# A change to a kernel

A Trainium2 kernel in raw Bass. Each change is traced through the code before it is run; then its result is given, and at the end why.

## The inputs

From the reference program:

~~~python
D_MODEL = 1024
BATCH = 1
SEQ = 128
DEPTH = 2
DEC_BATCH = 1
DEC_SEQ = 512
PAST_LEN = 128
GRID_W = 64
HEAD_DIM = 64
A_HEADS = 6
A_KV = 2
A_GRP = A_HEADS // A_KV
C_HEADS = 6
C_KV = 2
C_GRP = C_HEADS // C_KV
B_GROUPS = 4
B_GROUP_CH = 64
B_WIDTH = B_GROUPS * B_GROUP_CH
A_Q = A_HEADS * HEAD_DIM
A_KVW = A_KV * HEAD_DIM
C_Q = C_HEADS * HEAD_DIM
C_KVW = C_KV * HEAD_DIM
N_BRANCH = 3
WINDOW = 128
BLOCK = 128
CHUNK = 128
N_EXPERTS = 16
EXPERT_FF = 1024
CAP_FACTOR = 2
ROPE_THETA = 10000.0
ROPE_FREQS = HEAD_DIM // 4
EPS = 1e-6
SPLIT_SIZES = (A_Q, A_KVW, A_KVW, B_WIDTH, B_WIDTH, C_Q, C_KVW, C_KVW, N_BRANCH * D_MODEL)
SPLIT_IDX = tuple(int(i) for i in np.cumsum(SPLIT_SIZES)[:-1])
IN_WIDTH = sum(SPLIT_SIZES)
kernel_name = 'hybrid_diffusion_prefix_step'
_drawn_inputs = setup_inputs
def setup_inputs(seed: int = 0) -> dict:
    key = jax.random.key(seed)
    ks = iter(jax.random.split(key, 40))
    def nrm(shape, scale=1.0):
        return jax.random.normal(next(ks), shape, jnp.float32) * scale
    def gain(shape):
        return 1.0 + nrm(shape, 0.02)
    D, E, F = D_MODEL, N_EXPERTS, EXPERT_FF
    return {
        'x_prompt': nrm((BATCH, SEQ, D)),
        'x_sample': nrm((DEC_BATCH, DEC_SEQ, D)),
        'cache_a_k': nrm((DEC_BATCH, DEPTH, PAST_LEN, A_KV, HEAD_DIM)),
        'cache_a_v': nrm((DEC_BATCH, DEPTH, PAST_LEN, A_KV, HEAD_DIM)),
        'cache_c_k': nrm((DEC_BATCH, DEPTH, PAST_LEN, C_KV, HEAD_DIM)),
        'cache_c_v': nrm((DEC_BATCH, DEPTH, PAST_LEN, C_KV, HEAD_DIM)),
        'c': nrm((DEC_BATCH, D)),
        'c_ctx': nrm((D,)),
        'norm1_g': gain((DEPTH, D)),
        'w_mod': nrm((DEPTH, D, 6 * D), 0.5 * D ** -0.5),
        'b_mod': nrm((DEPTH, 6 * D), 0.01),
        'w_in': nrm((DEPTH, D, IN_WIDTH), D ** -0.5),
        'a_q_norm': gain((DEPTH, HEAD_DIM)),
        'a_k_norm': gain((DEPTH, HEAD_DIM)),
        'a_sink': nrm((DEPTH, A_HEADS), 0.5),
        'b_v_norm': gain((DEPTH, B_WIDTH)),
        'b_ws': nrm((DEPTH, B_GROUPS, CHUNK, CHUNK), CHUNK ** -0.5),
        'b_bs': gain((DEPTH, B_GROUPS, CHUNK)),
        'c_q_norm': gain((DEPTH, HEAD_DIM)),
        'c_k_norm': gain((DEPTH, HEAD_DIM)),
        'w_a_o': nrm((DEPTH, A_Q, D), A_Q ** -0.5),
        'w_b_o': nrm((DEPTH, B_WIDTH, D), B_WIDTH ** -0.5),
        'w_c_o': nrm((DEPTH, C_Q, D), C_Q ** -0.5),
        'w_out': nrm((DEPTH, D, D), D ** -0.5),
        'norm2_g': gain((DEPTH, D)),
        'w_router': nrm((DEPTH, D, E), D ** -0.5),
        'b_router': nrm((DEPTH, E), 0.01),
        'w_gate': nrm((DEPTH, E, D, F), D ** -0.5),
        'w_up': nrm((DEPTH, E, D, F), D ** -0.5),
        'w_down': nrm((DEPTH, E, F, D), F ** -0.5),
    }
def setup_inputs(seed=0):
    import zlib
    import numpy as np
    out = dict(_drawn_inputs(seed))
    spreads = {}
    factors = {'cache_a_k': 5.161,
     'cache_a_v': 4.39,
     'cache_c_k': 7.808,
     'cache_c_v': 7.114,
     'norm1_g': 2.931,
     'b_mod': 3.751,
     'a_q_norm': 8.0,
     'a_k_norm': 2.729,
     'a_sink': 8.0,
     'b_v_norm': 8.0,
     'b_bs': 8.0,
     'c_q_norm': 8.0,
     'c_k_norm': 2.906,
     'norm2_g': 6.106,
     'b_router': 8.0}
    for name, (base, spread) in spreads.items():
        noise = np.random.default_rng([zlib.crc32(name.encode()), seed]).standard_normal(out[name].shape)
        drawn = base * np.exp(spread * noise) if base else spread * noise
        out[name] = jnp.asarray(drawn.astype(out[name].dtype))
    for name, factor in factors.items():
        out[name] = (out[name] * factor).astype(out[name].dtype)
    return out
~~~

## The kernel

This version passes the check below. Parts that the changes do not touch are left out, as marked.

~~~python
from contextlib import ExitStack
import concourse.bass as bass
from concourse import mybir
D = 1024
KB = D // 128
NS = 4
NT = NS + 1
N = 128 * NT
DEPTH = 2
HD = 64
E = 16
CS, CP = 64, 16
CT = CS + CP
UB = 4
UNITS_E = 12 * E
AHEAD = 3
ERING = 5
FFC = 6
EPS = 1e-6
SCALE = HD ** -0.5
PARTS = [("gate", 0), ("up", 0)] + [p for e in range(E - 1) for p in (("gate", e + 1), ("down", e), ("up", e + 1))] + \
    [("down", E - 1)]
PART_NO = {p: i for i, p in enumerate(PARTS)}
TURNS_E = [("x", 0)] + [t for p in PARTS for t in ({"gate": [("x", 1)] if p[1] == 0 else [("h", p[1] - 1)],
                                                   "down": [("x", p[1] + 2)] if p[1] + 2 < E else [],
                                                   "up": []}[p[0]])] + [("h", E - 1)]
TURN_E = {t: i for i, t in enumerate(TURNS_E)}
TE = len(TURNS_E)
TURN_AT = {PART_NO[("gate", 0)]: ("x", 1)}
TURN_AT |= {PART_NO[("gate", e + 1)]: ("h", e) for e in range(E - 1)}
TURN_AT |= {PART_NO[("down", e)]: ("x", e + 2) for e in range(E - 2)}
QU, GV, WO = 7, 12, 4
WU = QU + GV + WO
NK = (2, 3, 3)
MC, MR = 8, 16
MODS = MC + MR
UNITS = 16
def unit(u):
    p, kv = divmod(u, 2)
    bi, item = divmod(p, 4)
    return 1 - bi, kv, item, 3 if item == 3 else 4, [4] if item == 3 else [0, 1, 2, 3, 5]
def span(u, b):
    br, kv, item, nt, blocks = unit(u)
    if item == 3 or br == 1 or b == 5:
        return 0, nt
    return max(b - 1, 0), min(b + 2, NS)
def score_steps(u):
    br, kv, item, nt, blocks = unit(u)
    return 1 if item == 3 else (5 if br else 4)
def weave(main, fill):
    out, k = [], 0
    for i, m in enumerate(main):
        out.append(m)
        while k < len(fill) and (k + 1) * len(main) <= (i + 1) * len(fill):
            out += fill[k]
            k += 1
    return out + [t for f in fill[k:] for t in f]
def attention(units):
    def first(u):
        return [("qt", u)] + [("s", u, i) for i in range(score_steps(u))]
    def second(u):
        blocks = unit(u)[4]
        out = []
        for i in range(len(blocks) + 1):
            if i < len(blocks):
                out.append(("st", u, blocks[i]))
            if i:
                out.append(("pv", u, blocks[i - 1]))
        return out
# ... lines 70 to 81 left out
def steps(l):
    mods = [(l, j) for j in range(MC, MODS)] + ([(l + 1, j) for j in range(MC)] if l + 1 < DEPTH else [])
    pending = []
    def mod():
        if pending:
            return [("ms", *pending.pop())]
        if mods:
            pending.append(mods.pop(0))
            return [("mp", *pending[0])]
        return []
    def part(wu, *parts):
        return [("w", wu, i) for i in parts] if wu < WU else []
# ... lines 94 to 203 left out
            s.append(("o", w, t))
            if t:
                s += part(QU + GV + w + 1, t - 1)
            if w == 0 and t:
                s += part(WU - 1, t - 1)
    for t in range(NT):
        for w in (2, 3):
            s.append(("o", w, t))
        s.append(("x1", t))
        if t >= 2:
            s.append(("h2", t - 2))
        if t >= 3:
            s.append(("rt", t - 3))
    s += [("h2", NT - 2), ("rt", NT - 3), ("h2", NT - 1), ("rt", NT - 2), ("rt", NT - 1)]
    assert not pending and not mods
    return s
STEPS = [steps(l) for l in range(DEPTH)]
ALL = [(l, *s) for l in range(DEPTH) for s in STEPS[l]]
def number(kinds):
    return {k: i for i, k in enumerate(k for k in ALL if k[1] in kinds)}
FG = number(("mp", "ms", "q", "g", "p", "o"))
def emptied_by_act(k):
    return k[1] in ("mp", "g", "q")
FA = {k: i for i, k in enumerate(k for k in FG if emptied_by_act(k))}
FD = {k: i for i, k in enumerate(k for k in FG if not emptied_by_act(k))}
FG_AT = list(FG)
TN = number(("ws", "kt", "qt", "mt", "nt", "sv", "ob"))
TN_AT = list(TN)
TA = {k: i for i, k in enumerate(k for k in TN if k[1] != "sv")}
TD = {k: i for i, k in enumerate(k for k in TN if k[1] in ("kt", "qt", "nt", "sv", "ob"))}
SN = number(("s",))
STN = number(("st",))
PVN = number(("pv",))
MO = number(("mp",))
MS_ROW = {k: i for i, k in enumerate(k for k in ALL if k[1] == "ms" and k[3] >= MC)}
GN = number(("g",))
PN = number(("p",))
MDN = number(("md",))
NSN = number(("ns",))
ON = number(("o",))
WN = number(("w",))
RN = number(("sq", "nr", "bn", "x1"))
def w_last(l, wu):
    if wu < QU:
        return FG[l, "q", wu, NT - 1]
    if wu < QU + GV:
        return FG[l, "g", wu - QU, 1, 1]
    return FG[l, "o", wu - QU - GV, NT - 1]
def w_slot(l, wu):
    return 2 if wu == WU - 1 else (l * (WU - 1) + wu) % 2
def w_before(l, wu):
    if wu == WU - 1:
        return FG[l, "p", GV - 1, 1, 1]
    if wu >= 2:
        return w_last(l, wu - 2)
    return w_last(l - 1, WU - 3 + wu) if l else None
def q_cols(u):
    return [("c", 0), ("c", 256), ("b", 256), ("b", 0), ("v", 0), ("a", 0), ("a", 256)][u]
EARLY = 5
def early(k):
    return k[0] == 0 and k[1] == "mp" and k[2] == 0 and k[3] < MC
MSLOT = [k for k in MO if not early(k)]
MSN = {k: i for i, k in enumerate(MSLOT)}
E_SLOT_N = [len(range(s, E * FFC, ERING)) for s in range(ERING)]
def w_part(k):
    return k[1] == "w" and k[3] == 0
def released(k):
    l, kind = k[:2]
# ... lines 272 to 282 left out
LOADS = [sorted([k for k in ALL if k[0] == l and (k[1] in ("mp", "wo") or w_part(k))] + [(l, "vgain")], key=released)
         for l in range(DEPTH)]
def build(nc, A, outs, scratch):
# ... lines 286 to 288 left out
    ALU = mybir.AluOpType
    ACT = mybir.ActivationFunctionType
    AX = mybir.AxisListType
# ... lines 292 to 294 left out
    with ctx:
        def sem(name):
            return ctx.enter_context(nc.semaphore(name))
        end = [(nc.sbuf_base + 31) // 32 * 32]
        def place(name, at, shape, dt=f32):
            t = nc.alloc_sbuf_tensor_at(name, shape, dt, offset=int(at))
            return t
        def small(name, shape, dt=f32):
            n = 4
            for d in shape[1:]:
                n *= d
            at = end[0]
            end[0] += (n + 31) // 32 * 32
            return place(name, at, shape, dt)
        ident = small("ident", [128, 128])
# ... lines 310 to 323 left out
        wr = small("wr", [128, KB, E])
# ... lines 325 to 341 left out
        K = 1024
        z_ring = end[0]
        z_hi = z_ring + 24 * K
        z_wo = z_hi + 16 * K
# ... lines 346 to 361 left out
        WR = [place(f"WR{i}", w_at[i], [128, KB, 256]) for i in range(3)]
        WL = [place(f"WL{i}", w_at[i], [128, KB, 256], f32r) for i in range(3)]
        WH = [place(f"WH{i}", (z_hi, z_hi + 8 * K, z_yc + 8 * K)[i], [128, KB, 256], f32r) for i in range(3)]
        MW = place("MW", z_ring + 16 * K, [128, KB, 256])
        MWE = place("MWE", z_ht, [128, EARLY, KB, 256])
        WOR = place("WOR", z_wo, [128, 2, 3, 256])
        WOL = place("WOL", z_wo, [128, 2, 3, 256], f32r)
        WOH = place("WOH", z_wo + 6 * K, [128, 2, 3, 256], f32r)
        HTH = place("HTH", z_ht, [128, KB, N], f32r)
        HTL = place("HTL", z_ht + 20 * K, [128, KB, N], f32r)
        MG = place("MG", z_mg, [128, KB, N])
        YB = place("YB", z_mg, [128, NT, 512])
        TB = place("TB", z_mg + 10 * K, [128, 2, 4, NT, HD])
        SQA = place("SQA", z_mg, [128, 2, 512])
        TMA = place("TMA", z_gs + 2560, [128, 512])
        YC = place("YC", z_yc, [128, NT, 512])
        YA = place("YA", z_ya, [128, NT, 512])
        OBH = place("OBH", z_ob, [128, 2, N], f32r)
        OBL = place("OBL", z_ob + 5 * K, [128, 2, N], f32r)
        OCH = place("OCH", z_oc, [128, 3, N], f32r)
        OCL = place("OCL", z_oc + 7680, [128, 3, N], f32r)
        OAH = place("OAH", z_yc, [128, 3, N], f32r)
        OAL = place("OAL", z_yc + 7680, [128, 3, N], f32r)
        VS = place("VS", z_vs, [128, 2, NT + 1, 2, HD + 1])
# ... lines 386 to 389 left out
        P = place("P", z_p, [128, 3, 512])
        NP = place("NP", z_np, [128, NS, 128])
        MX = place("MX", z_mt, [128, 2, NS, 66], f32r)
        GS = place("GS", z_gs, [128, 2, 320])
        GT = place("GT", z_gs + 2560, [128, 320])
        XS = [place(f"XS{i}", z_oc + 4 * K * i, [128, D]) for i in range(3)]
        XN = [place(f"XN{i}", z_oc + 12 * K + 4 * K * i, [128, D]) for i in range(2)]
        HM = [place(f"HM{i}", (z_oc + 20 * K, z_qs)[i], [128, D]) for i in range(2)]
        SQC = place("SQC", z_p, [128, 2, 512])
        TMC = place("TMC", z_p + 4 * K, [128, 512])
        JUNK = place("JUNK", z_p, [128, D])
        ROPE = place("ROPE", z_ks, [128, 2, NT, HD])
        GAIN = place("GAIN", z_ks + 2560, [128, 4, HD])
        WSR = place("WSR", z_ks + 4 * K, [128, 4, 128])
        WST = place("WST", z_oc + 8 * K, [128, 4, 128])
        VGAIN = place("VGAIN", z_oc + 10 * K, [128, 256])
        SQB = place("SQB", z_oc + 3 * K, [128, NT * 256])
        condrow = place("condrow", z_qs + 4 * K, [16, 128])
        maskf = place("maskf", z_qs + 5 * K, [128, 2, 128])
        ones = place("ones", z_qs + 6 * K, [128, 256])
        MTH = place("MTH", z_oc, [128, KB, N], f32r)
        MTL = place("MTL", z_oc + 20 * K, [128, KB, N], f32r)
        X1 = place("X1", z_oc + 40 * K, [128, NT, D])
        G16 = place("G16", z_ob + 6 * K, [16, 4, 128])
        B16 = place("B16", z_ob + 8 * K, [16, 4, 128])
        H2T = place("H2T", z_ht, [128, KB, N])
        XM = [place(f"XM{i}", z_ht + 20 * K + 4 * K * i, [128, D]) for i in range(2)]
        JUNK2 = place("JUNK2", z_ht + 28 * K, [128, D])
        G1 = place("G1", z_ht + 32 * K, [128, 2, D])
        UPD = place("UPD", z_wo, [128, 2, 256])
        M2 = place("M2", z_mg, [128, 2, 2, D])
        z_r = z_yc + 12 * K
        aff = place("aff", z_r, [128, NT, E])
        slots = place("slots", z_r + 512, [E, 2, CT])
        topv = place("topv", z_r + 1536, [48, CS])
        rmax = place("rmax", z_r + 1792, [128, NT])
        rsum = place("rsum", z_r + 1856, [128, NT])
        rrec = place("rrec", z_r + 1920, [128, NT])
        affT = place("affT", z_r + 2 * K, [48, 512])
        affT2 = place("affT2", z_r + 4 * K, [48, 512])
        e_at = [z_mg + 16 * K, z_ring, z_ring + 16 * K, z_ring + 32 * K, z_mg]
        ER = [place(f"ER{i}", e_at[i], [128, 4, D]) for i in range(ERING)]
        z_m = z_ring + 48 * K
# ... lines 433 to 442 left out
        ps = ctx.enter_context(nc.psum_tensor("ps", [128, 8, 512], f32))
# ... lines 444 to 453 left out
        PARS = 10
# ... lines 455 to 495 left out
        x_back = sem("x_back")
        rf_in = sem("rf_in")
        rf_ready = sem("rf_ready")
        g_saved = sem("g_saved")
        g1_in = sem("g1_in")
        m2_in = sem("m2_in")
        g2_in = sem("g2_in")
        x_ready = sem("x_ready")
        sq2_done = sem("sq2_done")
        xm_ready = sem("xm_ready")
        xm_saved = [sem(f"xm_saved{i}") for i in range(2)]
        x1_saved = sem("x1_saved")
        rt_done = sem("rt_done")
        lg_ready = sem("lg_ready")
        pe_ready = sem("pe_ready")
        aff_ready = sem("aff_ready")
        afft_done = sem("afft_done")
        slots_ready = sem("slots_ready")
        slott_done = sem("slott_done")
        idx_ready = sem("idx_ready")
        moe_init = sem("moe_init")
        xg_ready = [sem(f"xg_ready{b}") for b in range(2)]
        te_done = sem("te_done")
        te_hi = sem("te_hi")
        te_free = sem("te_free")
# ... lines 521 to 529 left out
        ADDED = [0, 16 * E, 16 * E + 32 * E]
        def rows_in(l, t):
            if l:
                return xs_d[128 * t:128 * t + 128]
            return A["x_sample"][0, 128 * t:128 * t + 128] if t < NS else A["x_prompt"][0]
        def rows_out(l, t):
            if l < DEPTH - 1:
                return xs_d[128 * t:128 * t + 128]
            return y_sample[0, 128 * t:128 * t + 128] if t < NS else y_prompt[0]
        def w_filled(eng, l, wu):
            n = l + 1 if wu == WU - 1 else (l * (WU - 1) + wu) // 2 + 1
            eng.wait_ge(w_in[w_slot(l, wu)], 16 * n)
        def w_free(eng, l, wu):
            b = w_before(l, wu)
            if b is not None:
                eng.wait_ge(fg_done, b + 1)
        def raw_of(n):
            m = n // 2
            return m % ERING, m // ERING, ER[m % ERING][:, 2 * (n % 2):2 * (n % 2) + 2]
        def pair(v):
            return ("B", "C", "A")[v // 4]
        def turned_out(tok, low):
            if tok[0] == "ob":
                o, i = (OBH, OBL)[low], tok[1]
                if i < 2:
                    return o[:, i, 0:512], ps[:, 5]
                return o[:, 0:2, 512:640], ps[:, 5, 0:256].rearrange("p (g n) -> p g n", g=2)
            bi, item = divmod(tok[1], 4)
            o = ((OCH, OCL), (OAH, OAL))[bi][low]
            if item < 3:
                return o[:, item, 0:512], ps[:, 5]
            return o[:, 0:3, 512:640], ps[:, 5, 0:384].rearrange("p (g n) -> p g n", g=3)
# ... lines 562 to 600 left out
                def par(dst, src):
                    sp.dma_start(dst, src).then_inc(par_in, 16)
# ... lines 603 to 641 left out
        def _(pool):
            pool.memset(ident[:, :], 0.0).then_inc(pool_step, 1)
            pool.memset(maskf[:, :, :], 0.0).then_inc(pool_step, 1)
            pool.wait_ge(pool_step, 2)
            pool.affine_select(out=ident[:, :], in_=ident[:, :], compare_op=ALU.not_equal, fill=1.0, base=0,
                               pattern=[[-1, 128]], channel_multiplier=1).then_inc(const_ready, 1)
            pool.affine_select(out=maskf[:, 0], in_=maskf[:, 0], compare_op=ALU.is_ge, fill=-1.0e30, base=0,
# ... lines 649 to 651 left out
            for l in range(DEPTH):
                for tok in STEPS[l]:
# ... lines 654 to 687 left out
                    elif kind == "g1":
# ... lines 689 to 692 left out
                        pool.wait_ge(md_lo, KB * (l + 1))
                        for a in range(2):
                            for s in range(2):
                                pool.dma_start(M2[:, a, s], g_d[s, 1 + a:2 + a].to_broadcast([128, D])
                                               ).then_inc(m2_in, 16)
                    elif kind == "h2":
                        t = tok[1]
                        pool.wait_ge(xm_ready, l * NT + t + 1)
                        pool.dma_start(xn_d[128 * t:128 * t + 128, :], XM[t % 2][:, :]).then_inc(xm_saved[t % 2], 16)
                        pool.dma_start(rows_out(l, t), X1[:, t]).then_inc(x1_saved, 16)
                for b, n in ((0, NT - NT // 2), (1, NT // 2)):
                    pool.wait_ge(xm_saved[b], 16 * n * (l + 1))
                pool.wait_ge(rt_done, l + 1)
                pool.wait_ge(x1_saved, 16 * NT * (l + 1))
                pool.sem_inc(moe_init, 1)
                pool.dma_start(g2bc[0:CS], g_d[0, 3:4, :].to_broadcast([CS, D])).then_inc(g2_in, 16)
                pool.dma_start(g2bc[CS:CT], g_d[1, 3:4, :].to_broadcast([CP, D])).then_inc(g2_in, 16)
                for n in range(AHEAD):
                    pool.wait_ge(hi_ready, l * UNITS_E + n + 1)
                    pool.tensor_tensor(w_lo[:, n % UB], raw_of(n)[2], w_hi[:, n % UB].bitcast(f32), ALU.subtract
                                       ).then_inc(lo_ready, 1)
                pool.wait_ge(idx_ready, l + 1)
                def gather(e):
                    if e >= 2:
                        pool.wait_ge(te_done, l * 2 * TE + 2 * TURN_E["x", e - 2] + 2)
                    pool.indirect_dma_start(xg[:, e % 2], None, xn_d,
                                            bass.IndirectOffsetOnAxis(ap=idxs[:, e:e + 1], axis=0)
                                            ).then_inc(xg_ready[e % 2], 16)
                def add(e):
                    pool.wait_ge(out_ready, l * E + e + 1)
                    pool.wait_ge(added, ADDED[l] + 16 * (1 + l // (DEPTH - 1)) * e)
                    o = osc[:, e % 2]
                    if l < DEPTH - 1:
                        pool.indirect_dma_start(xs_d, bass.IndirectOffsetOnAxis(ap=idxs[:, e:e + 1], axis=0), o, None,
                                                compute_op=ALU.add).then_inc(added, 16)
                    else:
                        pool.indirect_dma_start(y_sample[0], bass.IndirectOffsetOnAxis(ap=idxs[0:CS, e:e + 1], axis=0),
                                                o[0:CS], None, compute_op=ALU.add).then_inc(added, 16)
                        pool.indirect_dma_start(y_prompt[0], bass.IndirectOffsetOnAxis(ap=idxp[:, e:e + 1], axis=0),
                                                o[CS:CT], None, compute_op=ALU.add).then_inc(added, 16)
                gather(0)
                gather(1)
                for e in range(E):
                    if e + 2 < E:
                        gather(e + 2)
                    add(e)
                pool.wait_ge(added, ADDED[l + 1])
            pool.wait_ge(kv_saved, DEPTH * 64)
        @block.tensor
        def _(pe):
            pe.wait_ge(const_ready, 3)
            pe.wait_ge(cond_silu, 1)
            nc.tensor.transpose(ps[:, 4, 0:16], condrow[:, :], ident[0:16, 0:16]).then_inc(cond_done, 1)
            pe.wait_ge(cond_ready, 1)
            def bank_of(key):
                n = FG[key]
                if n >= 2:
                    b = FG_AT[n - 2]
                    if b in FA:
                        pe.wait_ge(f_act, FA[b] + 1)
                    else:
                        pe.wait_ge(f_dve, FD[b] + 1)
                return 6 + n % 2
            def t_bank(key):
                n = TN[key]
                if n:
                    b = TN_AT[n - 1]
                    if b in TD:
                        pe.wait_ge(t_dve, TD[b] + 1)
                    else:
                        pe.wait_ge(t_act, TA[b] + 1)
            def turned(srcs):
                for i, s in enumerate(srcs):
                    last = nc.tensor.transpose(ps[:, 5, 128 * i:128 * i + 128], s, ident[:, :])
                last.then_inc(t_done, 1)
            def h_turn(n, src):
                for h in range(2):
                    pe.wait_ge(hq_free[h], n)
                    for k in range(4):
                        last = nc.tensor.transpose(ps[:, 2 + h, 128 * k:128 * k + 128],
                                                   src[:, 512 * h + 128 * k:512 * h + 128 * k + 128], ident[:, :])
                    last.then_inc(hq_done, 1)
            for l in range(DEPTH):
                for tok in STEPS[l]:
# ... lines 777 to 900 left out
                    elif kind == "s":
# ... lines 902 to 926 left out
                        else:
# ... lines 928 to 935 left out
                            if i < NS - 1:
                                nc.tensor.matmul(ps[:, bank, w - 128:w], identr[:, :], maskr[:, 1], start=False,
                                                 stop=True, skip_group_check=True)
                            last = nc.tensor.matmul(ps[:, bank, w:w + 128], qi, k[:, 640:768], start=True, stop=True,
                                                    skip_group_check=True)
                        last.then_inc(s_done, 1)
                    elif kind == "mt":
# ... lines 943 to 946 left out
                        for t in range(nt):
                            last = nc.tensor.transpose(ps[0:65, 5, 128 * t:128 * t + 128],
                                                       MX[:, u % 2, t, 0:65].bitcast(f32), ident[:, :])
                        last.then_inc(t_done, 1)
                    elif kind == "st":
# ... lines 952 to 961 left out
                        kb = slice(128 * b, 128 * b + 128)
                        nc.tensor.matmul(out[:, c], KS1[:, kv, kb], QS1[:, u % 2, c], start=True, stop=False,
                                         skip_group_check=True)
                        last = nc.tensor.matmul(out[:, c], KS2[0:65, kv, kb], QS2[0:65, u % 2, c], start=False,
                                                stop=True, skip_group_check=True)
                        if br == 0 and b < NS:
                            for t, m in ((b - 1, 0), (b + 1, 1)):
                                if lo <= t < hi:
                                    last = nc.tensor.matmul(out[:, 128 * t:128 * t + 128], identr[:, :], maskr[:, m],
                                                            start=False, stop=True, skip_group_check=True)
                        last.then_inc(st_done, 1)
                    elif kind == "pv":
# ... lines 974 to 982 left out
                        for t in range(lo, hi):
                            last = nc.tensor.matmul(ps[:, 4, 65 * t:65 * t + 65], P[:, n % 3, 128 * t:128 * t + 128],
                                                    VS[:, br, b, kv, :], start=b == blocks[0] and t == lo,
                                                    stop=b == blocks[-1], skip_group_check=True)
                        last.then_inc(pv_done, 1)
                    elif kind == "nt":
                        p = tok[1]
                        nt = unit(2 * p)[3]
                        t_bank(key)
                        pe.wait_ge(n_ready, l * UNITS + 2 * p + 2)
                        turned([NP[:, t] for t in range(nt)])
                    elif kind == "h2":
                        t = tok[1]
                        pe.wait_ge(xm_ready, l * NT + t + 1)
                        if t == 0:
                            pe.wait_ge(s_red, max(SN[k] for k in SN if k[0] == l) + 1)
                        h_turn(l * 2 * NT + NT + t, XM[t % 2])
                    elif kind == "rt":
                        t = tok[1]
                        if t == 0:
                            pe.wait_ge(n_ready, (l + 1) * UNITS)
                        for h in range(2):
                            pe.wait_ge(hq_free[h], l * 2 * NT + NT + t + 1)
                        for k in range(KB):
                            last = nc.tensor.matmul(ps[:, 4, E * t:E * t + E], H2T[:, k, 128 * t:128 * t + 128],
                                                    wr[:, k], start=k == 0, stop=k == KB - 1)
                        if t == NT - 1:
                            last.then_inc(rt_done, 1)
                pe.wait_ge(aff_ready, l + 1)
                for t in range(NT):
                    last = nc.tensor.transpose(ps[0:E, 0 if t < NS else 1, 128 * (t % NS):128 * (t % NS) + 128],
                                               aff[:, t], ident[:, :])
                last.then_inc(afft_done, 1)
                pe.wait_ge(slots_ready, l + 1)
                for a in range(2):
                    nc.tensor.transpose(ps[0:CT, 0, E * a:E * a + E], slots[:, a], ident[0:E, 0:E])
                nc.tensor.transpose(ps[0:CP, 0, 2 * E:3 * E], slots[:, 0, CS:CT], ident[0:E, 0:E]).then_inc(slott_done, 1)
                def turn_rows(kind, e):
                    i = TURN_E[kind, e]
                    if kind == "x":
# ... lines 1023 to 1027 left out
                    for h in range(2):
                        pe.wait_ge(te_free, l * 2 * TE + 2 * i)
                        for k in range(4):
                            last = nc.tensor.transpose(ps[:, 6 + h, CT * k:CT * k + CT],
                                                       rows[:, 512 * h + 128 * k:512 * h + 128 * k + 128],
                                                       ident[0:CT, 0:CT])
                        last.then_inc(te_done, 1)
                pe.wait_ge(moe_init, l + 1)
                pe.wait_ge(idx_ready, l + 1)
                turn_rows("x", 0)
                for p, (part_, e) in enumerate(PARTS):
# ... lines 1039 to 1050 left out
                    for q in range(4):
                        n = 4 * p + q
                        pe.wait_ge(lo_ready, l * UNITS_E + n + 1)
                        for k in range(2):
                            for i, (a, w) in enumerate(((0, w_hi), (0, w_lo), (1, w_hi))):
                                for h in range(2):
                                    last = nc.tensor.matmul(ps[0:CT, bank + h], lhs[:, a, 2 * q + k],
                                                            w[:, n % UB, k, 512 * h:512 * h + 512],
                                                            start=q == 0 and k == 0 and i == 0,
# ... lines 1060 to 1066 left out
        def _(act):
            copy = lambda out, src, **kw: nc.scalar.activation(out, src, ACT.Copy, **kw)
            def root(out, src):
                nc.scalar.activation(out, src, ACT.Sqrt, bias=eps[:, :]).then_inc(rs_ready, 1)
# ... lines 1071 to 1074 left out
            for l in range(DEPTH):
                for tok in STEPS[l]:
# ... lines 1077 to 1092 left out
                    elif kind == "mp":
# ... lines 1094 to 1096 left out
                        if n >= 2:
                            b = list(MO)[n - 2]
                            act.wait_ge(fg_done, FG[[k for k in FG if k[1] == "ms" and k[2:] == b[2:]][0]] + 1)
                        copy(part[:, n % 2], ps[:, 6 + FG[key] % 2, 0:256]).then_inc(f_act, 1)
                    elif kind == "w":
                        _, wu, i = tok
# ... lines 1103 to 1106 left out
                        c = slice(2 * i, 2 * i + 2)
                        copy(WH[s][:, c], WR[s][:, c]).then_inc(w_high, 1)
                    elif kind == "wo":
                        v = tok[1]
                        nk = NK[v // 4]
                        act.wait_ge(wo_in[v % 2], 16 * (l * GV // 2 + v // 2 + 1))
                        if v >= 2:
                            act.wait_ge(fg_done, FG[l, "p", v - 2, 1, 1] + 1)
                        copy(WOH[:, v % 2, 0:nk], WOR[:, v % 2, 0:nk]).then_inc(wo_high, 1)
                    elif kind == "ht":
                        t = tok[1]
# ... lines 1118 to 1132 left out
                    elif kind == "q":
# ... lines 1134 to 1140 left out
                        else:
                            copy({"a": YA, "b": YB, "c": YC}[y][:, t, c:c + 256], src).then_inc(f_act, 1)
                    elif kind == "ns":
                        _, br, t = tok
# ... lines 1145 to 1155 left out
                    elif kind == "ws":
                        act.wait_ge(t_done, TN[key] + 1)
                        copy(WST[:, :, :].rearrange("p g n -> p (g n)"), ps[:, 5]).then_inc(t_act, 1)
                    elif kind == "gelu":
                        act.wait_ge(f_act, FA[l, "q", 3, 4] + 1)
# ... lines 1161 to 1165 left out
                    elif kind == "kt":
# ... lines 1167 to 1173 left out
                        copy(KS1[0:64, 1, c], ps[64:128, 5, 0:n])
                        copy(KS1[64:128, 1, c], ps[64:128, 5, 0:n]).then_inc(t_act, 1)
                    elif kind == "qt":
                        u = tok[1]
# ... lines 1178 to 1182 left out
                        copy(QS1[0:64, u % 2, 0:n], ps[half, 5, 0:n])
                        copy(QS1[64:128, u % 2, 0:n], ps[half, 5, 0:n]).then_inc(t_act, 1)
                    elif kind == "mt":
                        u = tok[1]
                        br, kv, item, nt, blocks = unit(u)
                        act.wait_ge(t_done, TN[key] + 1)
                        copy(QS2[64:65, u % 2, 0:128 * nt], ps[64:65, 5, 0:128 * nt], scale=-1.0).then_inc(t_act, 1)
                        if br == 0:
                            m = MX[:, u % 2, :, 64].bitcast(f32)
# ... lines 1192 to 1209 left out
                    elif kind in ("nt", "ob"):
# ... lines 1211 to 1214 left out
                        if tok == ("nt", 4):
                            act.wait_ge(fg_done, FG[l, "p", 3, 1, 1] + 1)
                            act.wait_ge(kv_saved, 64 * l + 32)
                        copy(out, src).then_inc(t_act, 1)
                    elif kind == "g":
                        _, v, s, h = tok
# ... lines 1221 to 1226 left out
                    elif kind == "md":
# ... lines 1228 to 1230 left out
                        act.wait_ge(f_dve, FD[l, "p", 8 + j // 2, j % 2, 1] + 1)
                        copy(MTH[:, j], MG[:, j], scale=0.5).then_inc(md_hi, 1)
                    elif kind == "x1":
                        t = tok[1]
# ... lines 1235 to 1238 left out
                        root(rs5[:, t:t + 1], st5[:, t:t + 1])
                    elif kind == "nr":
                        act.wait_ge(nred, (2 * l + 2 - tok[1]) * NT)
                        root(rs8[:, :], st8[:, :])
                    elif kind == "bn":
                        act.wait_ge(st4_ready, l + 1)
                        root(rs4[:, :], st4[:, :])
                    elif kind == "h2":
                        t = tok[1]
                        act.wait_ge(hq_done, l * 4 * NT + 2 * NT + 2 * t + 1)
                        copy(H2T[:, 0:4, 128 * t:128 * t + 128], ps[:, 2].rearrange("p (k n) -> p k n", k=4)
                             ).then_inc(hq_free[0], 1)
                act.wait_ge(lg_ready, l + 1)
                nc.scalar.activation(aff[:, :, :], aff[:, :, :], ACT.Exp).then_inc(pe_ready, 1)
                def hi(n):
                    slot, load, raw = raw_of(n)
                    act.wait_ge(e_in[slot], 16 * (l * E_SLOT_N[slot] + load + 1))
                    if n >= UB:
                        act.wait_ge(unit_used, l * UNITS_E + n - UB + 1)
                    copy(w_hi[:, n % UB], raw).then_inc(hi_ready, 1)
                def turned_hi(kind, e):
                    i = TURN_E[kind, e]
                    dst = xT[:, e % 2] if kind == "x" else hT
                    for h in range(2):
                        act.wait_ge(te_done, l * 2 * TE + 2 * i + h + 1)
                        copy(dst[:, 0, 4 * h:4 * h + 4], ps[:, 6 + h, 0:4 * CT].rearrange("p (k n) -> p k n", k=4)
                             ).then_inc(te_hi, 1)
                act.wait_ge(moe_init, l + 1)
# ... lines 1267 to 1285 left out
        def _(dve):
            steps_ = [0]
            TT, TS, STT = nc.vector.tensor_tensor, nc.vector.tensor_scalar, nc.vector.scalar_tensor_tensor
            def mark(ins):
                steps_[0] += 1
                ins.then_inc(dve_step, 1)
            def done(behind=0):
                dve.wait_ge(dve_step, steps_[0] - behind)
            def link(ins):
                mark(ins)
                done()
            dve.wait_ge(const_ready, 3)
            nc.vector.memset(eps[:, :], EPS)
            link(nc.vector.memset(condP[:, :, :], 0.0))
            nc.vector.tensor_copy(identr[:, :], ident[:, :])
            nc.vector.tensor_copy(maskr[:, :, :], maskf[:, :, :])
            nc.vector.tensor_reduce(sel[:, :], ident[:, :].rearrange("p (g s) -> p s g", g=4)[:, 0:2], axis=AX.X,
                                    op=ALU.add)
            dve.wait_ge(cond_done, 1)
            nc.vector.tensor_copy(condP[:, :, 0:2], ps[:, 4, 0:16].rearrange("p (s k) -> p k s", s=2)
                                  ).then_inc(cond_ready, 1)
            for l in range(DEPTH):
                for tok in STEPS[l]:
# ... lines 1309 to 1317 left out
                    elif kind == "ms":
# ... lines 1319 to 1330 left out
                        if (lm, j) == (l + 1, MC - 1) or (lm, j) == (0, MC - 1):
                            dve.wait_ge(f_dve, FD[key] + 1)
                            STT(modcol[:, lm, 1], modcol[:, lm, 1], 1.0, ncol[:, lm, :, None].to_broadcast([128, KB, 2]),
                                ALU.add, ALU.mult).then_inc(mod_ready, 1)
                    elif kind == "w":
                        _, wu, i = tok
# ... lines 1337 to 1377 left out
                    elif kind == "ns":
                        _, br, t = tok
                        dve.wait_ge(nsq_done, NSN[key] + 1)
                        nc.vector.tensor_reduce(st8[:, 8 * t:8 * t + 8], (SQA, SQC)[br][:, t % 2].rearrange("p (h d) -> p h d", h=8),
                                                axis=AX.X, op=ALU.add).then_inc(nred, 1)
                    elif kind == "nr":
                        dve.wait_ge(rs_ready, RN[key] + 1)
                        link(nc.vector.reciprocal(rs8[:, :], rs8[:, :]))
                    elif kind == "na":
# ... lines 1387 to 1404 left out
                        done()
                        TT(y, y, tm[:, :], ALU.add).then_inc(y_ready, 1)
                    elif kind == "bn":
                        dve.wait_ge(gelu_done, 2 * l + 2)
                        nc.vector.tensor_reduce(st4[:, :], SQB[:, :].rearrange("p (h d) -> p h d", h=4 * NT),
                                                axis=AX.X, op=ALU.add).then_inc(st4_ready, 1)
                        dve.wait_ge(vg_in, 16 * (l + 1))
                        v = YB[:, :, 256:512]
# ... lines 1413 to 1450 left out
                    elif kind == "s":
# ... lines 1452 to 1456 left out
                        if item == 3 or br and i == 4:
                            out = mx if item == 3 else mc
                            nc.vector.tensor_reduce(out[:, 0:nt], ps[:, bank, 0:128 * nt].rearrange(
                                "p (t n) -> p t n", t=nt), axis=AX.X, op=ALU.max).then_inc(s_red, 1)
                        else:
                            w = 512 if br else 128 * (min(i + 2, NS) - max(i - 1, 0) + 1)
                            nc.vector.reduce_max(mx[:, i:i + 1], ps[:, bank, 0:w], AX.X).then_inc(s_red, 1)
                        if i == score_steps(u) - 1:
                            dve.wait_ge(s_red, n + 1)
# ... lines 1466 to 1482 left out
                    elif kind == "nm":
# ... lines 1484 to 1488 left out
                        if br == 0:
                            dve.wait_ge(es_ready, l * 8 + u - 7)
                            link(TT(den[:, 0:nt], o[:, :, 64], es[:, u % 2, 0:nt], ALU.add))
                            link(nc.vector.reciprocal(rden[:, 0:nt], den[:, 0:nt]))
                        else:
                            link(nc.vector.reciprocal(rden[:, 0:nt], o[:, :, 64]))
                        if p:
                            dve.wait_ge(t_done, TN[l, "nt", p - 1] + 1)
# ... lines 1497 to 1503 left out
                    elif kind == "p":
# ... lines 1505 to 1513 left out
                        if v < 4:
                            STT(m, GS[:, n % 2], 1.0, src, ALU.add, ALU.mult).then_inc(f_dve, 1)
                        else:
                            link(STT(GT[:, :], GS[:, n % 2], 1.0, src, ALU.add, ALU.mult))
                            TT(m, m, GT[:, :], ALU.add).then_inc(f_dve, 1)
                    elif kind == "md":
                        j = tok[1]
                        dve.wait_ge(md_hi, MDN[key] + 1)
                        STT(MTL[:, j], MG[:, j], 0.5, MTH[:, j].bitcast(f32), ALU.mult, ALU.subtract).then_inc(md_lo, 1)
                    elif kind == "rg":
                        dve.wait_ge(rf_in, 96 * (l + 1))
                        link(TT(G16[:, :, :], G16[:, :, :], B16[:, :, :], ALU.add))
                        STT(G16[:, 2], G16[:, 2], 1.0, N16[:, :], ALU.add, ALU.mult).then_inc(rf_ready, 1)
                    elif kind == "o":
                        _, w, t = tok
                        s = 0 if t < NS else 1
                        c = slice(256 * w, 256 * w + 256)
                        n = ON[key]
                        dve.wait_ge(fg_done, FG[key] + 1)
                        if w == 0 and t == 0:
                            dve.wait_ge(g1_in, 32 * (l + 1))
                            dve.wait_ge(x_back, 16 * NT * (l + 1))
                        upd = UPD[:, n % 2]
                        TT(upd, ps[:, 6 + FG[key] % 2, 0:256], G1[:, s, c], ALU.mult).then_inc(f_dve, 1)
                        dve.wait_ge(f_dve, FD[key] + 1)
                        TT(X1[:, t, c], X1[:, t, c], upd, ALU.add).then_inc(x_ready, 1)
                    elif kind == "x1":
                        t = tok[1]
                        s = 0 if t < NS else 1
                        dve.wait_ge(rs_ready, RN[key] + 1)
                        link(nc.vector.reciprocal(rs5[:, t:t + 1], rs5[:, t:t + 1]))
                        if t == 0:
                            dve.wait_ge(m2_in, 64 * (l + 1))
                        if t >= 2:
                            dve.wait_ge(hq_done, l * 4 * NT + 2 * NT + 2 * (t - 1))
                            dve.wait_ge(xm_saved[t % 2], 16 * (l * ((NT + 1 - t % 2) // 2) + t // 2))
                        link(STT(XM[t % 2][:, :], X1[:, t], rs5[:, t:t + 1], M2[:, 1, s], ALU.mult, ALU.mult))
                        TT(XM[t % 2][:, :], XM[t % 2][:, :], M2[:, 0, s], ALU.add).then_inc(xm_ready, 1)
                    elif kind == "h2":
                        t = tok[1]
                        dve.wait_ge(hq_done, l * 4 * NT + 2 * NT + 2 * t + 2)
                        nc.vector.tensor_copy(H2T[:, 4:8, 128 * t:128 * t + 128],
                                              ps[:, 3].rearrange("p (k n) -> p k n", k=4)).then_inc(hq_free[1], 1)
                dve.wait_ge(rt_done, l + 1)
                bc = lambda a: a[:, :, None].to_broadcast([128, NT, E])
                link(TT(aff[:, :, :], ps[:, 4, 0:NT * E].rearrange("p (t e) -> p t e", t=NT),
                        brt[:, None, :].to_broadcast([128, NT, E]), ALU.add))
                link(nc.vector.tensor_reduce(rmax[:, :], aff[:, :, :], axis=AX.X, op=ALU.max))
                TT(aff[:, :, :], aff[:, :, :], bc(rmax), ALU.subtract).then_inc(lg_ready, 1)
                dve.wait_ge(pe_ready, l + 1)
                link(nc.vector.tensor_reduce(rsum[:, :], aff[:, :, :], axis=AX.X, op=ALU.add))
                link(nc.vector.reciprocal(rrec[:, :], rsum[:, :]))
                TT(aff[:, :, :], aff[:, :, :], bc(rrec), ALU.mult).then_inc(aff_ready, 1)
                link(nc.vector.memset(affT[:, :], -1.0e30))
                dve.wait_ge(afft_done, l + 1)
                link(nc.vector.tensor_copy(affT[0:E, :], ps[0:E, 0]))
                link(nc.vector.tensor_copy(affT[32:48, 0:128], ps[0:E, 1, 0:128]))
                w, rest = affT, affT2
                for r in range(0, CS, 8):
                    link(nc.vector.max(out=topv[:, r:r + 8], in_=w[:, :]))
                    if r + 8 < CS:
                        mark(nc.vector.match_replace(out=rest[:, :], in_to_replace=topv[:, r:r + 8], in_values=w[:, :],
# ... lines 1576 to 1581 left out
                nc.vector.tensor_copy(slots[:, 0, 0:CS], topi[0:E, :])
                TS(slots[:, 0, CS:CT], topi[32:48, 0:CP], 512.0, None, ALU.add)
                nc.vector.tensor_copy(slots[:, 1, 0:CS], topv[0:E, :])
                nc.vector.tensor_copy(slots[:, 1, CS:CT], topv[32:48, 0:CP]).then_inc(slots_ready, 1)
                dve.wait_ge(slott_done, l + 1)
                nc.vector.tensor_copy(colv[:, :], ps[0:CT, 0, E:2 * E])
                TS(idxp[:, :], ps[0:CP, 0, 2 * E:3 * E], -512.0, None, ALU.add)
                nc.vector.tensor_copy(idxs[:, :], ps[0:CT, 0, 0:E]).then_inc(idx_ready, 1)
                dve.wait_ge(moe_init, l + 1)
                def lo(n):
                    dve.wait_ge(hi_ready, l * UNITS_E + n + 1)
                    TT(w_lo[:, n % UB], raw_of(n)[2], w_hi[:, n % UB].bitcast(f32), ALU.subtract).then_inc(lo_ready, 1)
                def turned_lo(kind, e):
                    i = TURN_E[kind, e]
                    dst = xT[:, e % 2] if kind == "x" else hT
                    for h in range(2):
                        dve.wait_ge(te_hi, l * 2 * TE + 2 * i + h + 1)
                        TT(dst[:, 1, 4 * h:4 * h + 4], ps[:, 6 + h, 0:4 * CT].rearrange("p (k n) -> p k n", k=4),
                           dst[:, 0, 4 * h:4 * h + 4].bitcast(f32), ALU.subtract).then_inc(te_free, 1)
# ... lines 1601 to 1632 left out
def kernel(**inputs):
# ... lines 1634 to 1637 left out
    def units(w, rows=KB):
        n = w.shape[2] // 256
        return w.reshape(DEPTH, rows, 128, n, 256).transpose(0, 3, 2, 1, 4).reshape(DEPTH, n, 128, rows * 256)
# ... lines 1641 to 1675 left out
    for k, v in a.items():
        arrays[f"in_{k}"] = np.ascontiguousarray(v)
        aps[k] = nc.dram_tensor(f"in_{k}", v.shape, f32, kind="ExternalInput").ap()
    shapes = [(1, 128, D), (1, 512, D)] + [(1, DEPTH, 128, 2, HD)] * 4
    outs = [nc.dram_tensor(f"out_{i}", s, f32, kind="ExternalOutput").ap() for i, s in enumerate(shapes)]
    scratch = [nc.dram_tensor(n, s, f32, kind="Internal").ap()
# ... lines 1682 to 1686 left out
~~~

## The check

Each version is built for the chip and then run in the instruction-level simulator with its race detector on. The run must end, and the outputs must be finite and agree with the reference within bounds. A version can fail by a data race, a semaphore race, a deadlock, NaN or inf, wrong values, a read of memory that it has not written, or a refusal by the build. The simulator fills memory that was never written with NaN and refuses most reads of bytes that still belong to an earlier tile.

## Change 1, to the kernel above

~~~diff
--- before.py
+++ after.py
@@ -213,8 +213,11 @@
         if t >= 2:
             s.append(("h2", t - 2))
         if t >= 3:
-            s.append(("rt", t - 3))
-    s += [("h2", NT - 2), ("rt", NT - 3), ("h2", NT - 1), ("rt", NT - 2), ("rt", NT - 1)]
+            s.append(("rp", t - 3))
+        if t >= 4:
+            s.append(("rt", t - 4))
+    s += [("h2", NT - 2), ("rp", NT - 3), ("h2", NT - 1), ("rt", NT - 4), ("rp", NT - 2), ("rt", NT - 3),
+          ("rp", NT - 1), ("rt", NT - 2), ("rt", NT - 1)]
     assert not pending and not mods
     return s
 STEPS = [steps(l) for l in range(DEPTH)]
@@ -417,6 +420,9 @@
         JUNK2 = place("JUNK2", z_ht + 28 * K, [128, D])
         G1 = place("G1", z_ht + 32 * K, [128, 2, D])
         UPD = place("UPD", z_wo, [128, 2, 256])
+        WRP = place("WRP", z_wo + 8 * K, [128, KB, 32])
+        RPART = place("RPART", z_wo + 9 * K, [128, 2, 128])
+        sel16 = place("sel16", z_wo + 10 * K, [128, E])
         M2 = place("M2", z_mg, [128, 2, 2, D])
         z_r = z_yc + 12 * K
         aff = place("aff", z_r, [128, NT, E])
@@ -505,6 +511,9 @@
         xm_ready = sem("xm_ready")
         xm_saved = [sem(f"xm_saved{i}") for i in range(2)]
         x1_saved = sem("x1_saved")
+        wrp_ready = sem("wrp_ready")
+        rp_done = sem("rp_done")
+        rp_out = sem("rp_out")
         rt_done = sem("rt_done")
         lg_ready = sem("lg_ready")
         pe_ready = sem("pe_ready")
@@ -702,7 +711,7 @@
                         pool.dma_start(rows_out(l, t), X1[:, t]).then_inc(x1_saved, 16)
                 for b, n in ((0, NT - NT // 2), (1, NT // 2)):
                     pool.wait_ge(xm_saved[b], 16 * n * (l + 1))
-                pool.wait_ge(rt_done, l + 1)
+                pool.wait_ge(rt_done, NT * (l + 1))
                 pool.wait_ge(x1_saved, 16 * NT * (l + 1))
                 pool.sem_inc(moe_init, 1)
                 pool.dma_start(g2bc[0:CS], g_d[0, 3:4, :].to_broadcast([CS, D])).then_inc(g2_in, 16)
@@ -997,17 +1006,25 @@
                         if t == 0:
                             pe.wait_ge(s_red, max(SN[k] for k in SN if k[0] == l) + 1)
                         h_turn(l * 2 * NT + NT + t, XM[t % 2])
-                    elif kind == "rt":
+                    elif kind == "rp":
                         t = tok[1]
                         if t == 0:
                             pe.wait_ge(n_ready, (l + 1) * UNITS)
+                            pe.wait_ge(wrp_ready, l + 1)
                         for h in range(2):
                             pe.wait_ge(hq_free[h], l * 2 * NT + NT + t + 1)
+                        c = 128 * (t % 2)
                         for k in range(KB):
-                            last = nc.tensor.matmul(ps[:, 4, E * t:E * t + E], H2T[:, k, 128 * t:128 * t + 128],
-                                                    wr[:, k], start=k == 0, stop=k == KB - 1)
-                        if t == NT - 1:
-                            last.then_inc(rt_done, 1)
+                            g = k % 4
+                            last = nc.tensor.matmul(ps[32 * g:32 * g + 32, 4, c:c + 128], WRP[:, k],
+                                                    H2T[:, k, 128 * t:128 * t + 128], start=k < 4, stop=k >= 4,
+                                                    tile_position=(0, 32 * g))
+                        last.then_inc(rp_done, 1)
+                    elif kind == "rt":
+                        t = tok[1]
+                        pe.wait_ge(rp_out, l * NT + t + 1)
+                        nc.tensor.matmul(ps[:, 5, E * t:E * t + E], RPART[:, t % 2], sel16[:, :], start=True, stop=True
+                                         ).then_inc(rt_done, 1)
                 pe.wait_ge(aff_ready, l + 1)
                 for t in range(NT):
                     last = nc.tensor.transpose(ps[0:E, 0 if t < NS else 1, 128 * (t % NS):128 * (t % NS) + 128],
@@ -1248,6 +1265,13 @@
                         act.wait_ge(hq_done, l * 4 * NT + 2 * NT + 2 * t + 1)
                         copy(H2T[:, 0:4, 128 * t:128 * t + 128], ps[:, 2].rearrange("p (k n) -> p k n", k=4)
                              ).then_inc(hq_free[0], 1)
+                    elif kind == "rp":
+                        t = tok[1]
+                        act.wait_ge(rp_done, l * NT + t + 1)
+                        if t >= 2:
+                            act.wait_ge(rt_done, l * NT + t - 1)
+                        c = 128 * (t % 2)
+                        copy(RPART[:, t % 2], ps[:, 4, c:c + 128]).then_inc(rp_out, 1)
                 act.wait_ge(lg_ready, l + 1)
                 nc.scalar.activation(aff[:, :, :], aff[:, :, :], ACT.Exp).then_inc(pe_ready, 1)
                 def hi(n):
@@ -1533,6 +1557,10 @@
                         if w == 0 and t == 0:
                             dve.wait_ge(g1_in, 32 * (l + 1))
                             dve.wait_ge(x_back, 16 * NT * (l + 1))
+                            link(nc.vector.memset(WRP[:, :, :], 0.0))
+                            nc.vector.tensor_reduce(sel16[:, :], ident[:, :].rearrange("p (g s) -> p s g", g=4)[:, 0:E],
+                                                    axis=AX.X, op=ALU.add)
+                            nc.vector.tensor_copy(WRP[:, :, 0:E], wr[:, :, :]).then_inc(wrp_ready, 1)
                         upd = UPD[:, n % 2]
                         TT(upd, ps[:, 6 + FG[key] % 2, 0:256], G1[:, s, c], ALU.mult).then_inc(f_dve, 1)
                         dve.wait_ge(f_dve, FD[key] + 1)
@@ -1554,9 +1582,9 @@
                         dve.wait_ge(hq_done, l * 4 * NT + 2 * NT + 2 * t + 2)
                         nc.vector.tensor_copy(H2T[:, 4:8, 128 * t:128 * t + 128],
                                               ps[:, 3].rearrange("p (k n) -> p k n", k=4)).then_inc(hq_free[1], 1)
-                dve.wait_ge(rt_done, l + 1)
+                dve.wait_ge(rt_done, NT * (l + 1))
                 bc = lambda a: a[:, :, None].to_broadcast([128, NT, E])
-                link(TT(aff[:, :, :], ps[:, 4, 0:NT * E].rearrange("p (t e) -> p t e", t=NT),
+                link(TT(aff[:, :, :], ps[:, 5, 0:NT * E].rearrange("p (t e) -> p t e", t=NT),
                         brt[:, None, :].to_broadcast([128, NT, E]), ALU.add))
                 link(nc.vector.tensor_reduce(rmax[:, :], aff[:, :, :], axis=AX.X, op=ALU.max))
                 TT(aff[:, :, :], aff[:, :, :], bc(rmax), ALU.subtract).then_inc(lg_ready, 1)
~~~

### Trace

1. The hunks, in the diff's order.
   - The step list puts `("rp", t)` before `("rt", t)`. The tail becomes h2(3), rp(2), h2(4), rt(1), rp(3), rt(2), rp(4), rt(3), rt(4).
   - WRP (1024 bytes), RPART (1024 bytes) and sel16 (64 bytes) are placed at z_wo+8K, +9K and +10K.
   - Semaphores wrp_ready, rp_done and rp_out are added.
   - The pool's wait on rt_done now expects NT per layer.
   - On the tensor engine, rp writes bank 4 in four 32-partition strips at columns 128·(t%2). rt writes bank 5 at columns 16t.
   - On the scalar engine, rp copies bank 4 to RPART.
   - On the vector engine, o(0,0) builds WRP and sel16. The final logits read moves to bank 5.

2. Placement. Do the new buffers land on live bytes?
   - z_wo+8K to +10.1K lies inside WOH, which spans z_wo+6K to +12K. WOH feeds the `p` matmuls. The memset sits behind `dve.wait_ge(fg_done, FG[key] + 1)` for o(0,0), which the tensor engine issues after every `p`.
   - ER[3] spans z_ring+32K to +48K, which ends at z_wo+8K, so it stops just short.
   - UPD takes only the first 2 KiB.
   - z_m begins exactly at z_wo+8K, and its buffers are in lines left out. The printed writers (`turned_hi`, `turned_lo`, the gathers, g2bc) come after `moe_init`, which waits for rt_done NT·(l+1).
   - In layer 1, WOH is rewritten by the scalar engine. By then that engine has passed `lg_ready`, which follows the last rt.
   The space is sound on the printed lines.

3. Values.
   - WRP is zeroed and linked, then columns 0:16 take wr.
   - `ident` viewed as "p (g s) -> p s g" and reduced over g gives sel16[p, s] = 1 where p mod 32 = s, for s below 16.
   - In strip g, k = g has start=True and k = g+4 accumulates. The Trainium skill's PSUM page says a starting matmul clears the bits of its bank over the quadrants it writes, so strips do not disturb each other. Each group closes before the next tile's start in that quadrant.
   - RPART as stationary [128, 128] against sel16 [128, 16] sums the four partials into [128, 16].
   - Each rt starts afresh in bank 5. That clears bits and not data, so earlier tiles' columns survive.
   The arithmetic is right.

4. Producers.
   - sel16 is written before the copy that increments wrp_ready, and the vector queue is FIFO. The tensor engine waits `wrp_ready, l + 1` at rp(0).
   - wr is now read by the vector engine. Its load and any wait lie in lines left out, so nothing is concluded from it.

5. Legality. Each strip output has 32 partitions starting at 0, 32, 64 or 96, matching tile_position (0, 32g). Operands are fp32 in SBUF and the output is fp32 in PSUM. Column tiles may share a bank on disjoint partitions. Nothing printed is illegal.

6. Could it hang? The scalar engine's rp(2) needs rt_done 1, and rt(0) stands before rp(2) on the tensor queue. rp(3) needs 2 from rt(1), and rp(4) needs 3 from rt(2); both stand earlier. rt(t) needs rp_out t+1, from the copy of an earlier rp. Each chain resolves. Layer 1 adds 5 to each count, which agrees with NT increments per layer.

7. Bank 5 at rt(0). Are the last turned reads over? The vector engine's reads precede its xm_ready increments, which h2 on the tensor engine awaits. The scalar engine's precede its rp_out. Closed.

8. Reuse of the same bank 4 columns. rp(2) overwrites columns 0:128 read by the scalar copy of rp(0). rt(0) stands between and waits rp_out 1. rp(3) follows rt(1), with rp_out 2. rp(4) follows rt(2), with rp_out 3. The bytes are protected.

9. The alternate half is the next question: what orders rp(t+1), writing the other 128 columns of bank 4, against the scalar copy of rp(t)?
   - First trip: after rp(0) the tensor engine runs o(2,4), o(3,4) and h2(2), then rp(1). h2(2) and rp(1) wait only on hq_free for h2(1), which the scalar engine releases before its rp(0) copy. xm_ready 3 is older still. rt(0), with rp_out 1, is issued after rp(1).
   - Middle: before rp(2) stands rt(0), which proves only copy 0. h2(3) proves the scalar engine reached h2(2), which precedes copy 1. Copy 1 is unordered.
   - Last: rp(3) raises rp_done to 4, releasing copy 3. The next tensor instructions are rt(2), which needs only rp_out 3, and rp(4), which needs hq_free for h2(4). The scalar engine does h2(4) before copy 3, so that is already satisfied if it arrives at copy 3 promptly. rp(4)'s eight matmuls then follow at once, while the copy of [128, 128] is just starting.
   No line separates them.

10. Does that matter when the columns differ? The PSUM page says each bank in a partition is one RAM. A tensor write with a scalar read on the same bank and quadrant raises a collision even at disjoint columns, and the reader mostly gets wrong data. The copy reads all 128 partitions, so it touches every quadrant that rp(4) writes. The two halves of one bank are therefore not a usable double buffer. The old code wrote bank 4 for all five tiles and read it only after rt_done.

11. Ranking. Placement, counts and arithmetic hold. The fault met first is the bank conflict between an rp and the previous copy. It is open from rp(1) on, and overlap is very likely at rp(3)/rp(4). The forecast is a race report in layer 0. The remaining doubt is whether the detector tracks conflicts by bank or only by byte.

Verdict before the run: it fails with a data race (chance of passing: 23 in 100).

### Result

The version failed with a data race.

~~~text
PsumBankConflict: PSUM bank conflict (core 0): PE WRITE(ps) and the earlier Activation READ(ps) both use PSUM bank 4, partitions 0-31, and nothing orders them: the earlier instruction is Activation instruction #442 and engine PE is only synchronized with Activation instructions through #441.
Prior Instruction I-17586 : ACT Activation wait:S[rp_done]>=1 out=[dt.float32@RPART_152_set:[[256, 128], [1, 128]]] in=[dt.float32@ps_set+2048:[[4096, 128], [1, 128]], 0, 1, 0] func=ActivationFunctionType.Copy  update:S[rp_out]++1
Current Instruction I-6079 :  PE Matmult wait:S[hq_free1]>=7 out=[dt.float32@ps_set+2176:[[4096, 32], [1, 128]]] in=[dt.float32@H2T_145_set+128:[[5120, 128], [1, 128]], dt.float32@WRP_151_set:[[256, 128], [1, 32]]] start_tensor_calc=True stop_tensor_calc=False tile_size=(128, 32) tile_position=(0, 0) 
~~~

## Trying a fix

Step 9 found this: PE's Matmult on bank 4, columns from 128, is the first of rp(1), and Activation #442, waiting rp_done>=1, is the copy of rp(0). Each rp must wait for the preceding copy's rp_out before writing either half; one wait there covers every strip.

~~~diff
--- before.py
+++ after.py
@@ -1014,4 +1014,6 @@
                         for h in range(2):
                             pe.wait_ge(hq_free[h], l * 2 * NT + NT + t + 1)
+                        if t:
+                            pe.wait_ge(rp_out, l * NT + t)
                         c = 128 * (t % 2)
                         for k in range(KB):
~~~

Before rp(t), rp_out l·NT+t covers every copy through rp(t-1), so no copy can be reading bank 4. No cycle arises: rp(3) awaits copy 2, which needs rt(0), and rp(4) awaits copy 3, which needs rt(1); both stand earlier on PE. Copy 4 is covered by rt(4). The remaining risks are an overlap with buffers placed in left-out lines and router choices changed by the new summation order. Passing is likely. Chance of passing: 89 in 100.

The patched version passed the check.

The run confirms that the added `rp_out` wait cures the conflict without a deadlock; the patched version was not run on a chip. It gives up the overlap of rp(t+1)'s matmuls with the copy of rp(t), while `RPART` keeps both its buffers. "Each rp must wait for the preceding copy's rp_out" holds only while both halves share bank 4, and rp(0) has no earlier copy in its layer.

## Why change 1 failed

The Trainium skill's PSUM page gives the rule: two engines may not use one bank and 32-partition quadrant at once, disjoint columns included. Before the change only matmuls used bank 4 while the router's tiles were computed, and its one read waited for the last of them through `rt_done`. By that page a chip would be harmed whenever the two overlap: a collision error and, in most cases, wrong data in the copy. The overlap on a chip is not run.

The trace in hindsight. The forecast was right. Step 9 decided it, and its first trip is the reported pair; step 10 gave the rule.

One phrase in step 9 is false: "hq_free for h2(1), which the scalar engine releases". That engine releases only `hq_free[0]`; `hq_free[1]` comes from the vector engine's `tensor_copy`. The last trip of step 9 makes the same slip: rp(4) also waits `hq_free[1]` for h2(4), so the scalar engine's arrival at copy 3 does not by itself satisfy its wait. The missing order stands either way.

Steps 2 and 4 rested partly on left-out lines: the buffers at `z_m` and the load of `wr`. The result settles step 11's doubt: the detector tracks conflicts by bank and partitions, not by byte alone. The pass of the patched version found no fault in the placement, counts and arithmetic of steps 2 to 8.

To carry over. When a change double-buffers a matmul output that another engine evacuates, check that the two halves lie in different PSUM banks or quadrants; if they share both a bank and a quadrant, find the wait that orders each matmul after the previous copy, not only after the copy of the same columns.
